# A change to a kernel

A Trainium2 kernel in Tile. Each change is traced through the code before it is run; then its result is given, and at the end why.

## The inputs

From the reference program:

~~~python
D_MODEL = 1024
BATCH = 1
SEQ = 512
DEPTH = 1
CTX_LEN = 256
GRID_W = 64
CONV_DIM = D_MODEL
CONV_K = 31
SSM_EXPAND = 2
SSM_INNER = SSM_EXPAND * D_MODEL
SSM_HEAD_DIM = 64
SSM_HEADS = SSM_INNER // SSM_HEAD_DIM
SSM_GROUPS = 8
SSM_HPG = SSM_HEADS // SSM_GROUPS
SSM_STATE = 128
SSM_CONV_K = 5
SSM_CHUNK = 128
SSM_GN = SSM_GROUPS * SSM_STATE
XBC_DIM = SSM_INNER + 2 * SSM_GN
D_FF = 4 * D_MODEL
N_BRANCH = 2
COL_XBC = 0
COL_DT = COL_XBC + XBC_DIM
COL_Z = COL_DT + 2 * SSM_HEADS
COL_GLU = COL_Z + SSM_INNER
COL_GATE = COL_GLU + 2 * CONV_DIM
PROJ_DIM = COL_GATE + N_BRANCH * D_MODEL
EPS = 1e-6
kernel_name = "hybrid_conformer_ssd_prefix_dit_block"
F32 = jnp.float32
_first_inputs = setup_inputs
_narrow_inputs = setup_inputs
~~~

The reference program's inputs, by name, type and shape:

~~~text
x: float32 [1, 512, 1024]
c: float32 [1, 1024]
ctx: float32 [1, 256, 1024]
c_ctx: float32 [1024]
w_ada: float32 [1, 1024, 6144]
b_ada: float32 [1, 6144]
norm1_w: float32 [1, 1024]
norm2_w: float32 [1, 1024]
w_in: float32 [1, 1024, 10304]
conv_dw_w: float32 [1, 31, 1024]
conv_dw_b: float32 [1, 1024]
conv_ln_w: float32 [1, 1024]
conv_ln_b: float32 [1, 1024]
w_conv_out: float32 [1, 1024, 1024]
b_conv_out: float32 [1, 1024]
ssm_conv_w: float32 [1, 5, 4096]
ssm_conv_b: float32 [1, 4096]
ssm_dt_bias: float32 [1, 2, 32]
ssm_a_log: float32 [1, 2, 32]
ssm_d: float32 [1, 32]
ssm_norm_w: float32 [1, 2048]
w_ssm_out: float32 [1, 2048, 1024]
w_o: float32 [1, 1024, 1024]
w_mlp1: float32 [1, 1024, 4096]
w_mlp2: float32 [1, 4096, 1024]
final_norm_w: float32 [1024]
~~~

## The kernel

This version passes the check below.

~~~python
from contextlib import ExitStack, contextmanager
import numpy as np
import concourse.bass as bass
import concourse.tile as tile
from concourse import mybir
F32 = mybir.dt.float32
F32R = mybir.dt.float32r
AF = mybir.ActivationFunctionType
ALU = mybir.AluOpType
P = 128
D = 1024
KT = 8
T = 512
TC = 256
HEADS = 32
G = 8
NCH = 4
EPS = 1e-6
ROW = 64
CK = 31
V_N1, V_N2, V_FN = 0, 8, 16
V_LNW, V_LNB, V_BCO, V_DWB = 24, 32, 40, 48
V_ADA = 56
V_SNW, V_D = 104, 120
V_SCB, V_SCW = 136, 168
V_DWW = V_SCW + 32 * 5
NV = V_DWW + 8 * CK
W_DT = 0
W_GRP = 1
W_GLU = W_GRP + 6 * G
W_GATE = W_GLU + 16
NW_IN = W_GATE + 16
GLU_AT = (0, 1, 2, 3, 5, 6)
ROWS_AT_START = ()
W_EARLY, CTX_AT, FOUR_EARLY = 200, 1, 0
GLU_LATER, TAPS_LATER, LATE_LATER, DT_LATER, LN_LATER = 100, 600, 300, 300, 100
def build(tc, xT, ctxT, cond, crow, wada1, wada2, vecs, hv, cst, w_in, w_co, w_so, w_o, w_1, w_2, outT):
    nc = tc.nc
    with ExitStack() as es:
        cp = es.enter_context(tc.tile_pool(name="cp", bufs=1))
        big = es.enter_context(tc.tile_pool(name="big", bufs=4))
        wp = es.enter_context(tc.tile_pool(name="wp", bufs=2))
        tp = es.enter_context(tc.tile_pool(name="tp", bufs=2))
        dr = es.enter_context(tc.tile_pool(name="dr", bufs=1, space=bass.MemoryType.DRAM))
        pp = es.enter_context(tc.tile_pool(name="pp", bufs=3, space=bass.MemoryType.PSUM))
        V = cp.tile([P, NV], F32, name="V")
        C = cp.tile([P, 4, P], F32, name="C")
        ident, ones, mask_f, mask_b = (C[:, i, :] for i in range(4))
        def bigt(name, dt=F32, shape=(P, KT, T)):
            return big.tile(list(shape), dt, name=name, tag="big")
        def tmp(name="t0", dt=F32, n=T):
            return tp.tile([P, n], dt, name=name, tag="M", bufs=3)
        def acct(name):
            return cp.tile([P, T], F32, name=name, tag="acc", bufs=2)
        def vcol(i):
            return V[:, i:i + 1]
        @contextmanager
        def later(n):
            tc.cur_priority += n
            yield
            tc.cur_priority -= n
        def load_raw(src):
            raw = wp.tile([P, KT, P], F32, name="raw", tag="raw", bufs=2)
            nc.sync.dma_start(raw, src)
            return raw
        def load_w(src, hi=None, lo=None, early=W_EARLY):
            with later(-early):
                raw = load_raw(src)
                if hi is None:
                    hi = wp.tile([P, KT, P], F32R, name="whi", tag="whi")
                    lo = wp.tile([P, KT, P], F32R, name="wlo", tag="wlo")
                nc.scalar.copy(hi, raw)
                nc.vector.tensor_tensor(lo, raw, hi, ALU.subtract)
            return hi, lo
        def gemm(ps, w, rhs, start=True, stop=True, t0=0, t1=None):
            whi, wlo = w
            rhi, rlo = rhs
            ps = ps[:, t0:t1]
            for k in range(KT):
                nc.tensor.matmul(ps, lhsT=whi[:, k, :], rhs=rhi[:, k, t0:t1], start=start and k == 0, stop=False)
                nc.tensor.matmul(ps, lhsT=whi[:, k, :], rhs=rlo[:, k, t0:t1], start=False, stop=False)
                nc.tensor.matmul(ps, lhsT=wlo[:, k, :], rhs=rhi[:, k, t0:t1], start=False, stop=stop and k == KT - 1)
        psum_pools = [pp]
        turn = [0]
        def ps_big(n=T):
            pool = psum_pools[turn[0] % len(psum_pools)]
            turn[0] += 1
            return pool.tile([P, T], F32, name="ps", tag="ps")[:, :n]
        def split(v, hi, lo):
            nc.scalar.copy(hi, v)
            nc.vector.tensor_tensor(lo, v, hi, ALU.subtract)
        def rsqrt_mean(ps, n, cnt, name, pool=None):
            v = tp.tile([P, n], F32, name="rv", tag="Cd", bufs=3)
            nc.vector.tensor_scalar(v, ps, 1.0 / cnt, EPS, ALU.mult, ALU.add)
            r0 = tp.tile([P, n], F32, name="r0", tag="Cd", bufs=3)
            nc.scalar.activation(r0, v, AF.Sqrt)
            nc.vector.reciprocal(r0, r0)
            q = tp.tile([P, n], F32, name="rq", tag="Cd", bufs=3)
            nc.vector.tensor_tensor(q, r0, r0, ALU.mult)
            nc.vector.tensor_tensor(q, q, v, ALU.mult)
            nc.vector.tensor_scalar(q, q, -0.5, 1.5, ALU.mult, ALU.add)
            r = (pool or tp).tile([P, n], F32, name=name, tag=name if pool else "Z", bufs=1 if pool else 2)
            nc.vector.tensor_tensor(r, r0, q, ALU.mult)
            return r
        def allsum(acc, n, pool):
            s = pool.tile([P, T], F32, name="sum", tag="pm")[:, :n]
            nc.tensor.matmul(s, lhsT=ones, rhs=acc, start=True, stop=True)
            return s
        def rsqrt_rows(parts, n, cnt, pool, out=None):
            nch = n // P
            s = pool.tile([P, T], F32, name="rows", tag="pm")
            for i, part in enumerate(parts):
                for c in range(nch):
                    nc.tensor.matmul(
                        s[:, c:c + 1], lhsT=part[:, c * P:(c + 1) * P], rhs=ones[:, 0:1],
                        start=i == 0 and c == 0, stop=i == len(parts) - 1, skip_group_check=True)
            v, r, q = (tp.tile([P, nch], F32, name="rt", tag=f"rt{i}", bufs=2) for i in range(3))
            nc.vector.tensor_scalar(v, s[:, :nch], 1.0 / cnt, EPS, ALU.mult, ALU.add)
            nc.scalar.activation(r, v, AF.Sqrt)
            nc.vector.reciprocal(r, r)
            nc.vector.tensor_tensor(q, r, r, ALU.mult)
            nc.vector.tensor_tensor(q, q, v, ALU.mult)
            nc.vector.tensor_scalar(q, q, -0.5, 1.5, ALU.mult, ALU.add)
            nc.vector.tensor_tensor(r, r, q, ALU.mult)
            dg = tp.tile([P, nch, P], F32, name="dg", tag="Cd", bufs=3)
            nc.vector.tensor_tensor(
                dg, ident.unsqueeze(1).broadcast_to([P, nch, P]), r.unsqueeze(2).broadcast_to([P, nch, P]), ALU.mult)
            o = pool.tile([P, T], F32, name="spread", tag="pm")[:, :n]
            nc.tensor.matmul(o, lhsT=ones, rhs=dg.rearrange("p c t -> p (c t)"), start=True, stop=True)
            if out is not None:
                nc.scalar.copy(out, o)
                return out
            return o
        hh, hl = bigt("hh", F32R), bigt("hl", F32R)
        hc = bigt("hc", F32R, (P, 2, KT, TC))
        rh = (hh, hl)
        rc_ = (hc[:, 0], hc[:, 1])
        mod = cp.tile([P, 48, 2], F32, name="mod")
        sc = cp.tile([P, KT, 32], F32, name="sc")
        inner = ExitStack()
        py = inner.enter_context(tc.tile_pool(name="py", bufs=2, space=bass.MemoryType.PSUM))
        pm = inner.enter_context(tc.tile_pool(name="pm", bufs=3, space=bass.MemoryType.PSUM))
        with tc.tile_pool(name="st", bufs=1) as st:
            x_sb = st.tile([P, KT, T], F32, name="x_sb")
            c_sb = st.tile([P, KT, TC], F32, name="c_sb")
            nc.sync.dma_start(sc, cond)
            for k in range(0, KT, 2):
                nc.sync.dma_start(x_sb[:, k:k + 2], xT[:, k:k + 2])
            nc.sync.dma_start(V[:, :V_SNW], vecs[:, :V_SNW])
            nc.sync.dma_start(C[:, :2], cst[:, :2])
            nc.scalar.activation(sc, sc, AF.Silu)
            def stat(src, n, name):
                acc = st.tile([P, n], F32, name="acc_" + name)
                nc.scalar.activation(acc, src[:, 0, :], AF.Square)
                for k in range(1, KT):
                    q = tmp("sq")[:, :n]
                    nc.scalar.activation(q, src[:, k, :], AF.Square)
                    nc.vector.tensor_tensor(acc, acc, q, ALU.add)
                if name in ROWS_AT_START:
                    return rsqrt_rows([acc], n, D, pm, st.tile([P, n], F32, name=name))
                return rsqrt_mean(allsum(acc, n, pm), n, D, name, st)
            def enter(src, r, n, m, k, hi, lo):
                a = tmp("xr")[:, :n]
                nc.vector.tensor_tensor(a, src[:, k, :], r, ALU.mult)
                s1, s0 = mod[:, 8 + k, m:m + 1], mod[:, k, m:m + 1]
                nc.scalar.activation(hi, a, AF.Identity, bias=s0, scale=s1)
                nc.vector.tensor_scalar(a, a, s1, s0, ALU.mult, ALU.add)
                nc.vector.tensor_tensor(lo, a, hi, ALU.subtract)
            rx = stat(x_sb, T, "rx")
            wd = bigt("wd", F32R, (P, 2, KT, P))
            for i in range(4):
                blk = st.tile([P, KT, 512], F32, name="ablk", tag="ablk", bufs=2)
                for k in range(0, KT, 2):
                    nc.sync.dma_start(blk[:, k:k + 2], wada1[i, :, k:k + 2])
                if i == 0:
                    w_dt = load_w(w_in[W_DT], wd[:, 0], wd[:, 1], early=0)
                if i == 1:
                    w_b0 = load_w(w_in[W_GRP], early=0)
                if i == CTX_AT:
                    nc.sync.dma_start(c_sb, ctxT)
                if i == 2:
                    w_c0 = load_w(w_in[W_GRP + 1], early=0)
                ps = pm.tile([P, T], F32, name="aps", tag="pm")
                for k in range(KT):
                    for j in range(4):
                        nc.tensor.matmul(
                            ps[32 * j:32 * j + 32, 0:P], lhsT=sc[:, k, :], rhs=blk[:, k, j * P:(j + 1) * P],
                            start=k == 0, stop=k == KT - 1)
                rows = tp.tile([P, P], F32, name="arow", tag="arow", bufs=1)
                nc.scalar.copy(rows, ps[:, :P])
                pt = pm.tile([P, T], F32, name="apt", tag="pm")
                nc.tensor.transpose(pt[:, :P], rows, ident)
                ptv = pt[:, :P].rearrange("p (j m) -> p j m", m=32)
                for j, c in enumerate((2 * i, 2 * i + 1, 8 + 2 * i, 9 + 2 * i)):
                    nc.vector.tensor_scalar(mod[:, c, :], ptv[:, j, 0:2], vcol(V_ADA + c), None, ALU.add)
                for k in (2 * i, 2 * i + 1):
                    s1 = mod[:, 8 + k, :]
                    nc.vector.tensor_scalar(s1, s1, 1.0, vcol(V_N1 + k), ALU.add, ALU.mult)
                    enter(x_sb, rx, T, 0, k, hh[:, k, :], hl[:, k, :])
                if i == CTX_AT:
                    rc = stat(c_sb, TC, "rc")
            nc.sync.dma_start(V[:, V_SNW:], vecs[:, V_SNW:])
            for k in range(KT):
                enter(c_sb, rc, TC, 1, k, hc[:, 0, k, :], hc[:, 1, k, :])
        H2 = 2 * HEADS
        nc.sync.dma_start(C[:, 2:], cst[:, 2:])
        hvs = cp.tile([P, 2], F32, name="hvs")
        nc.sync.dma_start(hvs, hv)
        cfT = cp.tile([P, NCH, H2], F32, name="cfT")
        dtT = cp.tile([P, NCH, H2], F32, name="dtT")
        wgT = cp.tile([P, NCH + 2, H2], F32, name="wgT")
        decb = cp.tile([P, H2, 3], F32, name="decb")
        s_cf = dr.tile([H2, 2, T], F32, name="s_cf")
        s_dec = dr.tile([H2, 3], F32, name="s_dec")
        s_y = dr.tile([2 * KT, P, T], F32, name="s_y")
        conv = bigt("conv")
        def dt_gemm():
            ps, pc = (py.tile([P, T], F32, name="ps", tag="py")[:, :n] for n in (T, TC))
            gemm(ps, w_dt, rh)
            gemm(pc, w_dt, rc_)
            return ps, pc
        def dt_part(ps, pc):
            L = 3 * P
            v, a, u, z, z2 = (
                spool.tile([P, L], F32, name="d" + tag, tag=tag, bufs=1) for tag in ("xw0", "xw1", "xd0", "xd1", "hst"))
            d2 = conv.rearrange("p k t -> p (k t)")[:, :5 * L].rearrange("p (k t) -> p k t", t=L)
            dt_, wg, one, cf, ecf = (d2[:, i, :] for i in range(5))
            q4 = [slice(32 * i, 32 * i + 32) for i in range(4)]
            for i in (0, 2):
                nc.scalar.activation(v[q4[i]], ps[q4[i], :L], AF.Identity, bias=hvs[q4[i], 0:1])
                nc.scalar.activation(v[q4[i + 1], :P], ps[q4[i + 1], L:], AF.Identity, bias=hvs[q4[i + 1], 0:1])
                nc.scalar.activation(v[q4[i + 1], P:], pc[q4[i + 1]], AF.Identity, bias=hvs[q4[i + 1], 0:1])
            nc.vector.scalar_tensor_tensor(a, v, -1.0, v, ALU.mult, ALU.max)
            nc.scalar.activation(u, a, AF.Exp, scale=-1.0)
            nc.vector.tensor_scalar(a, u, 2.0, None, ALU.add)
            nc.vector.reciprocal(a, a)
            nc.vector.tensor_tensor(z, u, a, ALU.mult)
            nc.vector.tensor_tensor(z2, z, z, ALU.mult)
            nc.vector.tensor_scalar(u, z2, 1.0 / 15, None, ALU.mult)
            for n in (13, 11, 9, 7, 5, 3):
                nc.vector.scalar_tensor_tensor(u, u, 1.0 / n, z2, ALU.add, ALU.mult)
            nc.vector.scalar_tensor_tensor(u, u, 1.0, z, ALU.add, ALU.mult)
            nc.vector.tensor_scalar(v, v, 0.0, None, ALU.max)
            nc.vector.scalar_tensor_tensor(dt_, u, 2.0, v, ALU.mult, ALU.add)
            ea = tp.tile([P, 1], F32, name="ea", bufs=1)
            nc.scalar.activation(ea, hvs[:, 1:2], AF.Exp)
            nc.vector.tensor_scalar(z, dt_, ea, -1.0, ALU.mult, ALU.mult)
            f, b = slice(0, 64), slice(64, P)
            nc.vector.memset(one, 1.0)
            for rows, c in ((f, P), (q4[0], 2 * P), (b, P - 1), (q4[2], 2 * P - 1)):
                nc.vector.memset(one[rows, c:c + 1], 0.0)
            nc.vector.tensor_tensor_scan(cf[f], one[f], z[f], 0.0, ALU.mult, ALU.add)
            nc.vector.tensor_tensor_scan(cf[b][:, ::-1], one[b][:, ::-1], z[b][:, ::-1], 0.0, ALU.mult, ALU.add)
            ends = tp.tile([P, 3], F32, name="ends", bufs=1)
            for rows, i, c in ((f, 0, P - 1), (b, 0, 0), (q4[0], 1, 2 * P - 1), (q4[1], 1, L - 1), (b, 1, P),
                               (f, 2, L - 1), (q4[2], 2, 2 * P), (q4[3], 2, P)):
                nc.vector.tensor_copy(ends[rows, i:i + 1], cf[rows, c:c + 1])
            dec = tp.tile([P, 3], F32, name="dec", bufs=1)
            nc.scalar.activation(dec, ends, AF.Exp)
            for i in range(3):
                o = slice(i * P, (i + 1) * P)
                nc.scalar.activation(wg[:, o], cf[:, o], AF.Exp, bias=ends[:, i:i + 1], scale=-1.0)
            nc.vector.tensor_tensor(wg, wg, dt_, ALU.mult)
            nc.scalar.activation(ecf, cf, AF.Exp)
            for i, src in enumerate((cf, ecf)):
                for d in range(2):
                    o = slice(d * HEADS, (d + 1) * HEADS)
                    nc.sync.dma_start(s_cf[o, i, :L], src[q4[2 * d]])
                    nc.sync.dma_start(s_cf[o, i, L:], src[q4[2 * d + 1], :P])
            nc.sync.dma_start(s_dec[:HEADS], dec[q4[0]])
            for s, (rows, i) in enumerate(((q4[3], 0), (q4[2], 2), (q4[2], 1))):
                nc.sync.dma_start(s_dec[HEADS:, s:s + 1], dec[rows, i:i + 1])
            nc.sync.dma_start(decb, s_dec.unsqueeze(0).broadcast_to([P, H2, 3]))
            for src, dst in ((wg, wgT), (cf, cfT), (dt_, dtT)):
                pt = pm.tile([P, T], F32, name="dtp", tag="pm")
                for c in range(3):
                    nc.tensor.transpose(pt[:, c * P:(c + 1) * P], src[:, c * P:(c + 1) * P], ident)
                pv = pt[:, :L].rearrange("p (c d w h) -> p c d w h", c=3, d=2, w=2)
                dv = dst.rearrange("p c (d h) -> p c d h", d=2)
                nc.scalar.copy(dv[:, :3], pv[:, :, :, 0])
                n = dst.shape[1] - 3
                nc.scalar.copy(dv[:, 3:], pv[:, :n, :, 1])
        spool = inner.enter_context(tc.tile_pool(name="sp", bufs=2))
        def xbc(slot, ch, ctx_too, tag, bufs, w=None):
            w = w or load_w(w_in[slot])
            n = T + TC if ctx_too else T
            o = spool.tile([P, n], F32, name=tag, tag=tag, bufs=bufs)
            parts = [(ps_big(), 0, T, rh)]
            if ctx_too:
                parts.append((ps_big(TC), T, TC, rc_))
            for ps, off, L, rhs in parts:
                gemm(ps, w, rhs)
                oo = o[:, off:off + L]
                nc.scalar.activation(oo, ps, AF.Identity, bias=vcol(V_SCB + ch), scale=vcol(V_SCW + 5 * ch + 2))
                for j in (0, 1, 3, 4):
                    d = j - 2
                    lo, hi = max(0, -d), L - max(0, d)
                    nc.vector.scalar_tensor_tensor(
                        oo[:, lo:hi], ps[:, lo + d:hi + d], vcol(V_SCW + 5 * ch + j), oo[:, lo:hi], ALU.mult, ALU.add)
            nc.scalar.activation(o, o, AF.Silu)
            return o
        yacc = acct("yacc")
        cacc = acct("cacc")
        def proj(g):
            s = W_GRP + 6 * g
            Bt = xbc(s, 16 + g, True, "Bt", 2, None if g else w_b0)
            Ct = xbc(s + 1, 24 + g, False, "Ct", 2, None if g else w_c0)
            X = [xbc(s + 2 + j, 2 * g + j, True, "Xt", 4) for j in range(2)]
            Z = []
            for j in range(2):
                w = load_w(w_in[s + 4 + j])
                ps = ps_big()
                gemm(ps, w, rh)
                z = tp.tile([P, T], F32, name="Z", tag="Z", bufs=2)
                nc.scalar.activation(z, ps, AF.Silu)
                Z.append(z)
            return Bt, Ct, X, Z
        def bc(ap, shape):
            return ap.unsqueeze(len(shape) - 1).broadcast_to(shape)
        def ssd(g, Bt, Ct, X, Z):
            ch = lambda t, c: t[:, c * P:(c + 1) * P]
            cps = pm.tile([P, T], F32, name="cps", tag="pm")
            for c in range(NCH):
                nc.tensor.matmul(ch(cps, c), lhsT=ch(Bt, c), rhs=ch(Ct, c), start=True, stop=True)
            cbm = []
            for m in (mask_f, mask_b):
                t = spool.tile([P, NCH, P], F32, name="cbm", tag=f"cbm{len(cbm)}", bufs=1)
                nc.vector.tensor_tensor(
                    t, cps.rearrange("p (c q) -> p c q", q=P), m.unsqueeze(1).broadcast_to([P, NCH, P]), ALU.mult)
                cbm.append(t)
            Bk = spool.tile([P, 6 * P], F32, name="Bk", tag="Bk", bufs=1)
            for c0, n in ((0, 4), (4, 2)):
                pt = pm.tile([P, T], F32, name="bps", tag="pm")
                for c in range(n):
                    nc.tensor.transpose(ch(pt, c), ch(Bt, c0 + c), ident)
                nc.scalar.copy(Bk[:, c0 * P:(c0 + n) * P], pt[:, :n * P])
            xd = [spool.tile([P, NCH, 4, 64], F32, name=f"xd{d}", tag=f"xd{d}", bufs=1) for d in range(2)]
            xw = [spool.tile([P, 5, 4, 64], F32, name=f"xw{d}", tag=f"xw{d}", bufs=1) for d in range(2)]
            wi = [lambda c: c if c < 3 else c - 1, lambda c: c - 1]
            hs = lambda d: slice(d * HEADS + 4 * g, d * HEADS + 4 * g + 4)
            for c0 in (4, 0, 2):
                pt = pm.tile([P, T], F32, name="xps", tag="pm")
                for c in range(2):
                    for j in range(2):
                        nc.tensor.transpose(
                            pt[:, c * 256 + j * P:c * 256 + (j + 1) * P], ch(X[j], c0 + c), ident)
                ptv = pt.rearrange("p (c h e) -> p c h e", c=2, h=4)
                def scaled(dst, src, scal):
                    nc.vector.tensor_tensor(dst, src, bc(scal, [P, src.shape[1], 4, 64]), ALU.mult)
                for d in range(2):
                    lo = c0 + 1 if (d == 1 and c0 == 0) else c0
                    hi = c0 + 1 if (d == 0 and c0 == 2) else c0 + 2
                    scaled(xw[d][:, wi[d](lo):wi[d](hi - 1) + 1], ptv[:, lo - c0:hi - c0], wgT[:, lo:hi, hs(d)])
                    if c0 < 4:
                        scaled(xd[d][:, c0:c0 + 2], ptv, dtT[:, c0:c0 + 2, hs(d)])
            hst = spool.tile([P, NCH, 2, 256], F32, name="hst", tag="hst", bufs=1)
            def states(chunks):
                ps = pm.tile([P, T], F32, name="sps", tag="pm")
                for d in range(2):
                    for i, c in enumerate(chunks[d]):
                        nc.tensor.matmul(
                            ps[:, d * 256:(d + 1) * 256], lhsT=ch(Bk, c),
                            rhs=xw[d][:, wi[d](c)].rearrange("p h e -> p (h e)"),
                            start=i == 0, stop=i == len(chunks[d]) - 1)
                return ps
            nc.scalar.copy(hst[:, 0].rearrange("p d e -> p (d e)"), states(((4, 5), (4, 5))))
            for s in range(NCH - 1):
                ps = states(((s,), (3 - s,)))
                nxt = hst[:, s + 1].rearrange("p d (h e) -> p d h e", h=4)
                cur = hst[:, s].rearrange("p d (h e) -> p d h e", h=4)
                dv = decb.rearrange("p (d h) c -> p d h c", d=2)[:, :, 4 * g:4 * g + 4, s]
                nc.vector.tensor_tensor(nxt, cur, bc(dv, [P, 2, 4, 64]), ALU.mult)
                nc.vector.tensor_tensor(nxt, nxt, ps.rearrange("p (d h e) -> p d h e", d=2, h=4), ALU.add)
            for j in range(2):
                yps = py.tile([P, T], F32, name="yps", tag="py")
                for d in range(2):
                    Ms, Cs = [], []
                    for r in range(2):
                        hd = d * HEADS + 4 * g + 2 * j + r
                        cb_ = spool.tile([P, 2, T], F32, name="cfb", tag="cfb", bufs=3)
                        nc.sync.dma_start(cb_, s_cf[hd].unsqueeze(0).broadcast_to([P, 2, T]))
                        e = tp.tile([P, T], F32, name="e", tag="e", bufs=2)
                        for c in range(NCH):
                            nc.scalar.activation(
                                ch(e, c), cb_[:, 0, c * P:(c + 1) * P], AF.Relu, bias=cfT[:, c, hd:hd + 1], scale=-1.0)
                        nc.scalar.activation(e, e, AF.Exp, scale=-1.0)
                        M = tp.tile([P, T], F32, name="M", tag="M", bufs=3)
                        nc.vector.tensor_tensor(M, e, cbm[d].rearrange("p c q -> p (c q)"), ALU.mult)
                        Cd = tp.tile([P, T], F32, name="Cd", tag="Cd", bufs=3)
                        CD_ENG.tensor_tensor(Cd, Ct, cb_[:, 1, :], ALU.mult)
                        Ms.append(M)
                        Cs.append(Cd)
                    for c in range(NCH):
                        for k in range(2):
                            for r in range(2):
                                o = yps[64 * r:64 * r + 64, c * P:(c + 1) * P]
                                hr = 2 * j + r
                                if k == 0:
                                    nc.tensor.matmul(o, lhsT=xd[d][:, c, hr, :], rhs=ch(Ms[r], c),
                                                     start=d == 0 and c == 0, stop=False, skip_group_check=True)
                                else:
                                    s = c if d == 0 else 3 - c
                                    nc.tensor.matmul(o, lhsT=hst[:, s, d, hr * 64:hr * 64 + 64], rhs=ch(Cs[r], c),
                                                     start=False, stop=d == 1, skip_group_check=True)
                t = 2 * g + j
                yt = tp.tile([P, T], F32, name="yt", tag="yt", bufs=2)
                nc.vector.scalar_tensor_tensor(yt, X[j][:, :T], vcol(V_D + t), yps, ALU.mult, ALU.add)
                nc.vector.tensor_tensor(yt, yt, Z[j], ALU.mult)
                nc.sync.dma_start(s_y[t], yt)
                if t == 0:
                    nc.scalar.activation(yacc, yt, AF.Square)
                else:
                    q = spool.tile([P, T], F32, name="ysq", tag="ysq", bufs=1)
                    nc.scalar.activation(q, yt, AF.Square)
                    nc.gpsimd.tensor_tensor(yacc, yacc, q, ALU.add)
        def glu(t, pool, tag):
            wb = load_w(w_in[W_GLU + 2 * t])
            pb = ps_big()
            gemm(pb, wb, rh)
            sg = pool.tile([P, T], F32, name="sg", tag=tag, bufs=2)
            nc.scalar.activation(sg, pb, AF.Sigmoid)
            wa = load_w(w_in[W_GLU + 2 * t + 1])
            pa = ps_big()
            gemm(pa, wa, rh)
            nc.vector.tensor_tensor(sg, sg, pa, ALU.mult)
            return t, sg
        def taps(t, sg):
            u = sg.rearrange("p (r w) -> p r w", w=ROW)
            o = conv[:, t, :].rearrange("p (r w) -> p r w", w=ROW)
            wv = lambda j: vcol(V_DWW + t * CK + j)
            nc.scalar.activation(conv[:, t, :], sg, AF.Identity, bias=vcol(V_DWB + t), scale=wv(CK // 2))
            for j in range(CK):
                d = j - CK // 2
                if d == 0:
                    continue
                lo, hi = max(0, -d), ROW - max(0, d)
                nc.vector.scalar_tensor_tensor(
                    o[:, :, lo:hi], u[:, :, lo + d:hi + d], wv(j), o[:, :, lo:hi], ALU.mult, ALU.add)
            if t == 0:
                nc.scalar.copy(cacc, conv[:, 0, :])
            else:
                nc.gpsimd.tensor_tensor(cacc, cacc, conv[:, t, :], ALU.add)
        CD_ENG = nc.gpsimd
        dps = dt_gemm()
        with later(DT_LATER):
            dt_part(*dps)
        cur = proj(0)
        for g in range(G):
            ssd(g, *cur)
            if g + 1 < G:
                cur = proj(g + 1)
            if g in GLU_AT:
                with later(GLU_LATER):
                    q = glu(GLU_AT.index(g), spool, "sg")
                with later(TAPS_LATER):
                    taps(*q)
        late = list(range(len(GLU_AT), KT))
        inner.close()
        b2 = es.enter_context(tc.tile_pool(name="b2", bufs=5))
        p2 = es.enter_context(tc.tile_pool(name="p2", bufs=4, space=bass.MemoryType.PSUM))
        pm = es.enter_context(tc.tile_pool(name="pm2", bufs=1, space=bass.MemoryType.PSUM))
        def big2(name, dt=F32, shape=(P, KT, T)):
            return b2.tile(list(shape), dt, name=name, tag="b2")
        gs = big2("gs")
        gc = big2("gc")
        yh, yl = [], []
        def y_split(i):
            yh.append(big2(f"yh{i}", F32R))
            yl.append(bigt("yl1", F32R) if i else big2("yl0", F32R))
            for k in range(KT):
                y = tp.tile([P, T], F32, name="yr", tag="yt")
                nc.sync.dma_start(y, s_y[8 * i + k])
                nc.scalar.activation(yh[i][:, k, :], y, AF.Copy, scale=vcol(V_SNW + 8 * i + k))
                nc.vector.scalar_tensor_tensor(
                    yl[i][:, k, :], y, vcol(V_SNW + 8 * i + k), yh[i][:, k, :], ALU.mult, ALU.subtract)
        def gate(dst, base, t):
            w = load_w(w_in[W_GATE + base + t])
            ps = ps_big()
            gemm(ps, w, rh)
            nc.scalar.activation(dst[:, t, :], ps, AF.Sigmoid)
        for t in late:
            q = glu(t, tp, "e")
            with later(LATE_LATER):
                taps(*q)
        psum_pools[:] = [pp, p2]
        ry = rsqrt_mean(allsum(yacc, T, pm), T, 2 * D, "ry")
        gate(gs, 8, 0)
        y_split(0)
        y_split(1)
        for t in range(1, KT):
            gate(gs, 8, t)
        for t in range(KT):
            gate(gc, 0, t)
        with later(LN_LATER):
            sm = allsum(cacc, T, pm)
            mean = tp.tile([P, T], F32, name="mean", tag="e")
            nc.scalar.activation(mean, sm, AF.Identity, scale=1.0 / D)
            vacc = acct("vacc")
            for t in range(KT):
                nc.vector.tensor_tensor(conv[:, t, :], conv[:, t, :], mean, ALU.subtract)
                if t == 0:
                    nc.scalar.activation(vacc, conv[:, t, :], AF.Square)
                else:
                    q = tmp("sq")
                    nc.scalar.activation(q, conv[:, t, :], AF.Square)
                    nc.vector.tensor_tensor(vacc, vacc, q, ALU.add)
            rl = rsqrt_mean(allsum(vacc, T, pm), T, D, "rl")
            ch_, cl_ = bigt("ch", F32R), bigt("cl", F32R)
            for t in range(KT):
                q = conv[:, t, :]
                nc.vector.tensor_tensor(q, q, rl, ALU.mult)
                nc.scalar.activation(q, q, AF.Silu, bias=vcol(V_LNB + t), scale=vcol(V_LNW + t))
                split(q, ch_[:, t, :], cl_[:, t, :])
        crs = []
        for i in range(2):
            r = tp.tile([P, T], F32, name="crs", tag="e")
            nc.sync.dma_start(r, crow[:, i * T:(i + 1) * T].broadcast_to([P, T]))
            nc.scalar.activation(r, r, AF.Silu)
            crs.append(r)
        def ada_col(c):
            for i in range(2):
                h = tp.tile([P, T], F32, name="aw", tag="yt")
                nc.sync.dma_start(h, wada2[c - 16, :, i * T:(i + 1) * T])
                nc.vector.tensor_tensor_reduce(
                    h, h, crs[i], 1.0, mod[:, c, 1:2] if i else vcol(V_ADA + c), ALU.mult, ALU.add, mod[:, c, 1 - i:2 - i])
        for j in range(KT):
            ps = ps_big()
            for i in range(2):
                w = load_w(w_so[i, j])
                gemm(ps, w, (yh[i], yl[i]), start=i == 0, stop=i == 1)
            nc.vector.tensor_tensor(gs[:, j, :], gs[:, j, :], ry, ALU.mult)
            nc.vector.tensor_tensor(gs[:, j, :], gs[:, j, :], ps, ALU.mult)
            for c in (16 + j, 24 + j, 32 + j):
                ada_col(c)
        mh, ml = big2("mh", F32R), big2("ml", F32R)
        for j in range(KT):
            w = load_w(w_co[j])
            ps = ps_big()
            gemm(ps, w, (ch_, cl_))
            q = tmp("uc")
            nc.vector.scalar_tensor_tensor(q, ps, vcol(V_BCO + j), gc[:, j, :], ALU.add, ALU.mult)
            nc.vector.tensor_tensor(q, q, gs[:, j, :], ALU.add)
            split(q, mh[:, j, :], ml[:, j, :])
        x1 = big2("x1")
        nc.sync.dma_start(x1, xT)
        HALF = ((0, 256), (256, 512))
        def four_w(srcs, hpool, lpool, name):
            hi = hpool(name + "h", F32R, (P, 4, KT, P))
            lo = lpool(name + "l", F32R, (P, 4, KT, P))
            return [load_w(srcs[j], hi[:, j], lo[:, j], early=FOUR_EARLY) for j in range(4)]
        def residual(j, ps, gcol, a, b):
            nc.vector.scalar_tensor_tensor(
                x1[:, j, a:b], ps[:, a:b], mod[:, gcol + j, 0:1], x1[:, j, a:b], ALU.mult, ALU.add)
        nacc = acct("nacc")
        def sumsq(j, a, b):
            if j == 0:
                nc.scalar.activation(nacc[:, a:b], x1[:, j, a:b], AF.Square)
                return None
            q = tmp("sq")
            nc.scalar.activation(q[:, a:b], x1[:, j, a:b], AF.Square)
            if j == KT - 1:
                return q
            nc.vector.tensor_tensor(nacc[:, a:b], nacc[:, a:b], q[:, a:b], ALU.add)
        def with_norm(srcs, rhs, gcol, keep, finish):
            for j in range(4):
                w = load_w(srcs[j])
                ps = ps_big()
                gemm(ps, w, rhs)
                residual(j, ps, gcol, 0, T)
                sumsq(j, 0, T)
            keep = keep()
            for a, b in HALF:
                for j in range(4, KT):
                    ps = ps_big()
                    gemm(ps, keep[j - 4], rhs, t0=a, t1=b)
                    residual(j, ps, gcol, a, b)
                    q = sumsq(j, a, b)
                finish(a, b, rsqrt_rows([nacc[:, a:b], q[:, a:b]], b - a, D, pm))
        for k in range(KT):
            s1 = mod[:, 32 + k, 0:1]
            nc.vector.tensor_scalar(s1, s1, 1.0, vcol(V_N2 + k), ALU.add, ALU.mult)
        h2h, h2l = bigt("h2h", F32R), bigt("h2l", F32R)
        def modulate(a, b, r):
            for k in range(KT):
                q = tmp("xr")[:, a:b]
                s1, s0 = mod[:, 32 + k, 0:1], mod[:, 24 + k, 0:1]
                nc.vector.tensor_tensor(q, x1[:, k, a:b], r, ALU.mult)
                nc.scalar.activation(h2h[:, k, a:b], q, AF.Identity, bias=s0, scale=s1)
                nc.vector.tensor_scalar(q, q, s1, s0, ALU.mult, ALU.add)
                nc.vector.tensor_tensor(h2l[:, k, a:b], q, h2h[:, k, a:b], ALU.subtract)
        first = []
        def keep_o():
            keep = four_w(w_o[4:], bigt, big2, "wo")
            first.extend(load_w(w_1[t], early=FOUR_EARLY) for t in range(2))
            first.extend(four_w(w_1[2:6], big2, bigt, "w1"))
            return keep
        with_norm(w_o, (mh, ml), 16, keep_o, modulate)
        for q in range(4):
            gh, gl = bigt("gh", F32R), big2("gl", F32R)
            for t in range(KT):
                w = q == 0 and t < 6 and first[t] or load_w(w_1[q * KT + t])
                ps = ps_big()
                if q == 0 and t < 6:
                    for a, b in HALF:
                        gemm(ps, w, (h2h, h2l), t0=a, t1=b)
                else:
                    gemm(ps, w, (h2h, h2l))
                r = tmp("relu")
                nc.scalar.activation(r, ps, AF.Relu)
                nc.vector.tensor_tensor(r, r, r, ALU.mult)
                split(r, gh[:, t, :], gl[:, t, :])
                if q == 0:
                    ada_col(40 + t)
            if q < 3:
                for j in range(KT):
                    w = load_w(w_2[q, j])
                    ps = ps_big()
                    gemm(ps, w, (gh, gl))
                    residual(j, ps, 40, 0, T)
        def write(a, b, r):
            for k in range(KT):
                nc.vector.scalar_tensor_tensor(
                    x1[:, k, a:b], x1[:, k, a:b], vcol(V_FN + k), r, ALU.mult, ALU.mult)
                nc.sync.dma_start(outT[:, k, a:b], x1[:, k, a:b])
        with_norm(w_2[3], (gh, gl), 40, lambda: four_w(w_2[3, 4:], bigt, big2, "w2"), write)
def _layout(inp):
    c = np.ascontiguousarray
    def vec(a):
        return a.reshape(-1, P).T
    def wtiles(w):
        k, n = w.shape
        return c(w.reshape(k // P, P, n // P, P).transpose(2, 1, 0, 3))
    w_in = inp["w_in"][0]
    XBC = 4096
    heads = np.repeat(np.arange(64).reshape(2, 1, 32), 2, axis=1).reshape(-1)
    tiles = [w_in[:, XBC:XBC + 64][:, heads]]
    zb = XBC + 64
    col = lambda o: w_in[:, o:o + P]
    for g in range(G):
        tiles += [col(2048 + P * g), col(3072 + P * g), col(256 * g), col(256 * g + P),
                  col(zb + 256 * g), col(zb + 256 * g + P)]
    gb = zb + 2048
    for t in range(KT):
        tiles += [col(gb + D + P * t), col(gb + P * t)]
    tiles += [col(gb + 2 * D + P * t) for t in range(16)]
    w_ada = inp["w_ada"][0]
    order = [j for i in range(4) for j in (2 * i, 2 * i + 1, 8 + 2 * i, 9 + 2 * i)]
    wa = np.stack([w_ada[:, j * P:(j + 1) * P] for j in order]).reshape(4, 4, KT, P, P)
    cond = np.zeros((P, KT, 32), w_in.dtype)
    cond[:, :, 0] = vec(inp["c"][0])
    cond[:, :, 1] = vec(inp["c_ctx"])
    vecs = [vec(inp["norm1_w"][0]), vec(inp["norm2_w"][0]), vec(inp["final_norm_w"]),
            vec(inp["conv_ln_w"][0]), vec(inp["conv_ln_b"][0]), vec(inp["b_conv_out"][0]), vec(inp["conv_dw_b"][0]),
            vec(inp["b_ada"][0]), vec(inp["ssm_norm_w"][0]), vec(np.repeat(inp["ssm_d"][0], 64)), vec(inp["ssm_conv_b"][0]),
            inp["ssm_conv_w"][0].reshape(5, 32, P).transpose(2, 1, 0).reshape(P, -1),
            inp["conv_dw_w"][0].reshape(CK, 8, P).transpose(2, 1, 0).reshape(P, -1)]
    i = np.arange(P)
    cst = np.stack([np.eye(P), np.ones((P, P)), i[:, None] <= i[None, :], i[:, None] >= i[None, :]], 1)
    return {
        "xT": c(inp["x"][0].T.reshape(KT, P, T).transpose(1, 0, 2)),
        "ctxT": c(inp["ctx"][0].T.reshape(KT, P, TC).transpose(1, 0, 2)),
        "cond": cond,
        "crow": c(inp["c"]),
        "wada1": c(wa.transpose(0, 3, 2, 1, 4).reshape(4, P, KT, 512)),
        "wada2": c(w_ada[:, 2 * D:].T.reshape(32, P, D)),
        "vecs": c(np.concatenate(vecs, 1)),
        "hv": c(np.stack([inp["ssm_dt_bias"][0].reshape(-1), inp["ssm_a_log"][0].reshape(-1)], 1)[heads]),
        "cst": c(cst.astype(np.float32)),
        "w_in": c(np.stack([t.reshape(KT, P, P).transpose(1, 0, 2) for t in tiles])),
        "w_co": wtiles(inp["w_conv_out"][0]),
        "w_so": c(inp["w_ssm_out"][0].reshape(2, KT, P, 8, P).transpose(0, 3, 2, 1, 4)),
        "w_o": wtiles(inp["w_o"][0]),
        "w_1": wtiles(inp["w_mlp1"][0]),
        "w_2": c(inp["w_mlp2"][0].reshape(4, KT, P, 8, P).transpose(0, 3, 2, 1, 4)),
    }
def kernel(**inputs):
    import concourse.bacc as bacc
    from concourse.bass_utils import run_bass_kernel_spmd
    arrays = _layout({k: np.asarray(v) for k, v in inputs.items()})
    nc = bacc.Bacc("TRN2", target_bir_lowering=False, num_devices=1)
    args = {}
    feeds = {}
    for name, a in arrays.items():
        feeds[f"in_{name}_dram"] = a
        args[name] = nc.dram_tensor(f"in_{name}_dram", a.shape, mybir.dt.from_np(a.dtype), kind="ExternalInput").ap()
    args["outT"] = nc.dram_tensor("out_0_dram", (P, KT, T), F32, kind="ExternalOutput").ap()
    with tile.TileContext(nc) as tc:
        build(tc, **args)
    r = run_bass_kernel_spmd(nc, [feeds], core_ids=[0])
    o = r.results[0]["out_0_dram"]
    return np.ascontiguousarray(o.transpose(1, 0, 2).reshape(D, T).T)[None]
~~~

## The check

Each version is built for the chip and then run in the instruction-level simulator with its race detector on. The run must end, and the outputs must be finite and agree with the reference within bounds. A version can fail by a data race, a semaphore race, a deadlock, NaN or inf, wrong values, a read of memory that it has not written, or a refusal by the build. The simulator fills memory that was never written with NaN and refuses most reads of bytes that still belong to an earlier tile. Tile gives a tile its slot at its first write; tiles of one tag take their slots in the order in which the code first writes them, while other ready work may be reordered; a deadlock over slots is found when the kernel is built.

## Change 1, to the kernel above

~~~diff
--- before.py
+++ after.py
@@ -32,7 +32,9 @@
 NW_IN = W_GATE + 16
 GLU_AT = (0, 1, 2, 3, 5, 6)
 ROWS_AT_START = ()
-W_EARLY, CTX_AT, FOUR_EARLY = 200, 1, 0
+W_EARLY, CTX_AT, FOUR_EARLY = 300, 1, 0
+CD_BUFS, E_BUFS, CF_BUFS = 3, 3, 3
+STT = True
 GLU_LATER, TAPS_LATER, LATE_LATER, DT_LATER, LN_LATER = 100, 600, 300, 300, 100
 def build(tc, xT, ctxT, cond, crow, wada1, wada2, vecs, hv, cst, w_in, w_co, w_so, w_o, w_1, w_2, outT):
     nc = tc.nc
@@ -206,7 +208,7 @@
         nc.sync.dma_start(C[:, 2:], cst[:, 2:])
         hvs = cp.tile([P, 2], F32, name="hvs")
         nc.sync.dma_start(hvs, hv)
-        cfT = cp.tile([P, NCH, H2], F32, name="cfT")
+        ncfT = cp.tile([P, NCH, H2], F32, name="ncfT")
         dtT = cp.tile([P, NCH, H2], F32, name="dtT")
         wgT = cp.tile([P, NCH + 2, H2], F32, name="wgT")
         decb = cp.tile([P, H2, 3], F32, name="decb")
@@ -222,7 +224,7 @@
         def dt_part(ps, pc):
             L = 3 * P
             v, a, u, z, z2 = (
-                spool.tile([P, L], F32, name="d" + tag, tag=tag, bufs=1) for tag in ("xw0", "xw1", "xd0", "xd1", "hst"))
+                spool.tile([P, L], F32, name="d" + tag, tag=tag, bufs=1) for tag in ("xw0", "xw1", "xt", "ysq", "hst"))
             d2 = conv.rearrange("p k t -> p (k t)")[:, :5 * L].rearrange("p (k t) -> p k t", t=L)
             dt_, wg, one, cf, ecf = (d2[:, i, :] for i in range(5))
             q4 = [slice(32 * i, 32 * i + 32) for i in range(4)]
@@ -271,15 +273,16 @@
             for s, (rows, i) in enumerate(((q4[3], 0), (q4[2], 2), (q4[2], 1))):
                 nc.sync.dma_start(s_dec[HEADS:, s:s + 1], dec[rows, i:i + 1])
             nc.sync.dma_start(decb, s_dec.unsqueeze(0).broadcast_to([P, H2, 3]))
-            for src, dst in ((wg, wgT), (cf, cfT), (dt_, dtT)):
+            for src, dst in ((wg, wgT), (cf, ncfT), (dt_, dtT)):
                 pt = pm.tile([P, T], F32, name="dtp", tag="pm")
                 for c in range(3):
                     nc.tensor.transpose(pt[:, c * P:(c + 1) * P], src[:, c * P:(c + 1) * P], ident)
                 pv = pt[:, :L].rearrange("p (c d w h) -> p c d w h", c=3, d=2, w=2)
                 dv = dst.rearrange("p c (d h) -> p c d h", d=2)
-                nc.scalar.copy(dv[:, :3], pv[:, :, :, 0])
+                sign = -1.0 if dst is ncfT else 1.0
+                nc.scalar.activation(dv[:, :3], pv[:, :, :, 0], AF.Copy, scale=sign)
                 n = dst.shape[1] - 3
-                nc.scalar.copy(dv[:, 3:], pv[:, :n, :, 1])
+                nc.scalar.activation(dv[:, 3:], pv[:, :n, :, 1], AF.Copy, scale=sign)
         spool = inner.enter_context(tc.tile_pool(name="sp", bufs=2))
         def xbc(slot, ch, ctx_too, tag, bufs, w=None):
             w = w or load_w(w_in[slot])
@@ -334,7 +337,7 @@
                 for c in range(n):
                     nc.tensor.transpose(ch(pt, c), ch(Bt, c0 + c), ident)
                 nc.scalar.copy(Bk[:, c0 * P:(c0 + n) * P], pt[:, :n * P])
-            xd = [spool.tile([P, NCH, 4, 64], F32, name=f"xd{d}", tag=f"xd{d}", bufs=1) for d in range(2)]
+            xt = spool.tile([P, NCH, 4, 64], F32, name="xt", tag="xt", bufs=1)
             xw = [spool.tile([P, 5, 4, 64], F32, name=f"xw{d}", tag=f"xw{d}", bufs=1) for d in range(2)]
             wi = [lambda c: c if c < 3 else c - 1, lambda c: c - 1]
             hs = lambda d: slice(d * HEADS + 4 * g, d * HEADS + 4 * g + 4)
@@ -351,8 +354,8 @@
                     lo = c0 + 1 if (d == 1 and c0 == 0) else c0
                     hi = c0 + 1 if (d == 0 and c0 == 2) else c0 + 2
                     scaled(xw[d][:, wi[d](lo):wi[d](hi - 1) + 1], ptv[:, lo - c0:hi - c0], wgT[:, lo:hi, hs(d)])
-                    if c0 < 4:
-                        scaled(xd[d][:, c0:c0 + 2], ptv, dtT[:, c0:c0 + 2, hs(d)])
+                if c0 < 4:
+                    nc.scalar.copy(xt[:, c0:c0 + 2], ptv)
             hst = spool.tile([P, NCH, 2, 256], F32, name="hst", tag="hst", bufs=1)
             def states(chunks):
                 ps = pm.tile([P, T], F32, name="sps", tag="pm")
@@ -373,35 +376,45 @@
                 nc.vector.tensor_tensor(nxt, nxt, ps.rearrange("p (d h e) -> p d h e", d=2, h=4), ALU.add)
             for j in range(2):
                 yps = py.tile([P, T], F32, name="yps", tag="py")
-                for d in range(2):
-                    Ms, Cs = [], []
-                    for r in range(2):
+                Ms, Cs = [], ([], [])
+                for r in range(2):
+                    for d in range(2):
                         hd = d * HEADS + 4 * g + 2 * j + r
-                        cb_ = spool.tile([P, 2, T], F32, name="cfb", tag="cfb", bufs=3)
+                        cb_ = spool.tile([P, 2, T], F32, name="cfb", tag="cfb", bufs=CF_BUFS)
                         nc.sync.dma_start(cb_, s_cf[hd].unsqueeze(0).broadcast_to([P, 2, T]))
-                        e = tp.tile([P, T], F32, name="e", tag="e", bufs=2)
+                        e = (spool if d else tp).tile([P, T], F32, name="e", tag="e" if d else "M", bufs=E_BUFS if d else 3)
                         for c in range(NCH):
                             nc.scalar.activation(
-                                ch(e, c), cb_[:, 0, c * P:(c + 1) * P], AF.Relu, bias=cfT[:, c, hd:hd + 1], scale=-1.0)
-                        nc.scalar.activation(e, e, AF.Exp, scale=-1.0)
-                        M = tp.tile([P, T], F32, name="M", tag="M", bufs=3)
-                        nc.vector.tensor_tensor(M, e, cbm[d].rearrange("p c q -> p (c q)"), ALU.mult)
-                        Cd = tp.tile([P, T], F32, name="Cd", tag="Cd", bufs=3)
+                                ch(e, c), cb_[:, 0, c * P:(c + 1) * P], AF.Exp, bias=ncfT[:, c, hd:hd + 1])
+                        nc.vector.scalar_tensor_tensor(
+                            e, e, 1.0, cbm[d].rearrange("p c q -> p (c q)"), ALU.min, ALU.mult)
+                        if d == 0 or not STT:
+                            for c in range(NCH):
+                                nc.scalar.activation(ch(e, c), ch(e, c), AF.Copy, scale=dtT[:, c, hd:hd + 1])
+                        if d == 0:
+                            M = e
+                        elif not STT:
+                            nc.vector.tensor_tensor(M, M, e, ALU.add)
+                        else:
+                            for c in range(NCH):
+                                nc.vector.scalar_tensor_tensor(
+                                    ch(M, c), ch(e, c), dtT[:, c, hd:hd + 1], ch(M, c), ALU.mult, ALU.add)
+                        Cd = (spool if d else tp).tile([P, T], F32, name="Cd", tag="Cd", bufs=CD_BUFS if d else 3)
                         CD_ENG.tensor_tensor(Cd, Ct, cb_[:, 1, :], ALU.mult)
-                        Ms.append(M)
-                        Cs.append(Cd)
+                        Cs[d].append(Cd)
+                    Ms.append(M)
+                for k in range(3):
                     for c in range(NCH):
-                        for k in range(2):
-                            for r in range(2):
-                                o = yps[64 * r:64 * r + 64, c * P:(c + 1) * P]
-                                hr = 2 * j + r
-                                if k == 0:
-                                    nc.tensor.matmul(o, lhsT=xd[d][:, c, hr, :], rhs=ch(Ms[r], c),
-                                                     start=d == 0 and c == 0, stop=False, skip_group_check=True)
-                                else:
-                                    s = c if d == 0 else 3 - c
-                                    nc.tensor.matmul(o, lhsT=hst[:, s, d, hr * 64:hr * 64 + 64], rhs=ch(Cs[r], c),
-                                                     start=False, stop=d == 1, skip_group_check=True)
+                        for r in range(2):
+                            o = yps[64 * r:64 * r + 64, c * P:(c + 1) * P]
+                            hr = 2 * j + r
+                            if k == 2:
+                                nc.tensor.matmul(o, lhsT=xt[:, c, hr, :], rhs=ch(Ms[r], c),
+                                                 start=False, stop=True, skip_group_check=True)
+                            else:
+                                s = 3 - c if k else c
+                                nc.tensor.matmul(o, lhsT=hst[:, s, k, hr * 64:hr * 64 + 64], rhs=ch(Cs[k][r], c),
+                                                 start=k == 0 and c == 0, stop=False, skip_group_check=True)
                 t = 2 * g + j
                 yt = tp.tile([P, T], F32, name="yt", tag="yt", bufs=2)
                 nc.vector.scalar_tensor_tensor(yt, X[j][:, :T], vcol(V_D + t), yps, ALU.mult, ALU.add)
~~~

### Trace

1. The hunks in order.
- Constants: `W_EARLY` goes from 200 to 300; `CD_BUFS, E_BUFS, CF_BUFS` are all 3; `STT = True`.
- `cfT` becomes `ncfT`, same shape [P, 4, 64].
- `dt_part`: scratch `u` and `z` move from tags "xd0"/"xd1" to "xt"/"ysq".
- The transposed copies become `AF.Copy` with `scale=sign`, with -1.0 for `ncfT`.
- `ssd`: two `xd` tiles become one `xt` tile, [P, 4, 4, 64]. The scaled writes become one ScalarE copy from PSUM.
- `ssd` inner loop: r outside d; Exp directly; min and mask on VectorE; dt applied to the decay matrix; both directions summed into `M`. `e` and `Cd` for d=1 come from `spool`; `e` for d=0 uses tag "M" of `tp`. The matmuls run k=0,1 (states) and then k=2 (one `xt` product).

2. Algebra of the decay. Before: `AF.Relu` with bias cf_k and scale -1, then Exp with scale -1, which gives exp(min(0, cf_q - cf_k)). After: `AF.Exp, bias=ncfT[:, c, hd:hd + 1]` gives exp(cf_q - cf_k), and `e, e, 1.0, cbm..., ALU.min, ALU.mult` clamps at 1 and multiplies by the masked C·B. Since exp is monotone, min(exp(a), 1) = exp(min(a, 0)). The values are the same.

3. Can the new Exp overflow? For a masked pair, such as k=127, q=0 in direction 0, cf_q - cf_k is the positive sum of |dt·A| over the chunk. Above about 88 the fp32 result is +inf, and the printed inputs do not give `ssm_a_log` or the dt bias. If inf appears, min(inf, 1) is 1, and `cbm` is 0 there, so the product is 0. The clamp comes before the mask, so inf·0 is never formed. Every later reader sees finite data. What remains is only whether a transient inf in scratch `e` is itself reported; no printed line decides that.

4. Is dt applied on the right index? Before, `xd[d]` had x[k, e]·dt[k], with token k on partitions. Now `M` has k on partitions and q along the free dimension. `dtT[:, c, hd:hd + 1]` is a [P, 1] scalar for token k of chunk c. For g=0, j=0, r=0: d=0 gives hd=0, and d=1 gives hd=32. For g=7, j=1, r=1: 31 and 63. For d=0 ScalarE scales `e` in place; for d=1 `ch(e, c)·dt + ch(M, c)` adds into M. Both directions used the same x, so x·(M_f dt_f + M_b dt_b) is the old sum. The identity holds.

5. Who writes `ncfT`, and with what sign? The tuple `(cf, ncfT)` feeds the transpose; `sign = -1.0 if dst is ncfT else 1.0` covers both copies, the first three chunks and chunk 3 (n = 4 - 3 = 1). `wgT` and `dtT` keep 1.0. All four chunks are written before `ssd(0)` reads them, and no reader of `cfT` remains. ScalarE computes func(scale·in + bias), so Copy with -1 negates. Closed.

6. `xt` coverage. Loop order is c0 = 4, 0, 2. At 4, `if c0 < 4` is false; at 0, chunks 0–1 are written; at 2, chunks 2–3. The matmul reads `xt[:, c, hr, :]` for c 0–3 and hr 0–3. `ptv` is [P, 2, 4, 64], as is the destination slice. ScalarE may read PSUM. Every byte has a writer.

7. Accumulation in `yps`, one bank. For r=0 (partitions 0–63) and r=1 (64–127) the quadrants differ. Start is set at k=0, c=0 once per r. The Trainium skill's PSUM page says first_mm clears the bits of the whole bank over the written quadrants, and later matmuls without it overwrite where the bit is clear. So (k=0, c=1..3) overwrite, and k=1 and k=2 add. Could another column's matmul go ahead of the start? At k=0, c=0 needs `hst[:, 0]` and `Cs[0][r]`; c=1 needs the same `Cs` and the later `hst[:, 1]`. k=1, c=3 also uses state 0, but needs `Cs[1][r]`, written after `Cs[0][r]` on the same GpSimd queue. The start comes first in the code. State indices: k=0 uses c, k=1 uses 3-c, as before. Closed.

8. Slots. Tag "M" in `tp` has 3: two live per j until the k=2 matmuls, so the fourth tile waits on the first j's matmuls, which need nothing from it. `tp` "Cd": two per j of 3; `spool` "Cd": two per j of 3. `spool` "e": each ends at its `M` addition. "cfb": four per j through 3 slots, each ending after its Exp reads and its Cd product. Taking r=0 d=0, r=0 d=1, r=1 d=0, r=1 d=1, no first write waits on a later tile of its own tag. No cycle.

9. Scratch tags in `dt_part`. "xt" and "ysq" have bufs=1, and their [P, 384] tiles are 1536 B. `u` and `z` have their last reads inside `dt_part` (the scans for `z`). `ssd(0)` writes `xt` afterwards, and "ysq" is first needed at t=1. `dt_part` does not wait on those later tiles. `spool` exists before the call of `dt_part`. No cycle.

10. Space in bytes per partition, with 32-byte rounding. `cp`: 2304 + 2048 + 4096 + 384 + 1024 + 32 + 1024 + 1024 + 1536 + 768 = 14240. `big` 65536. `wp` 24576. `tp`: 6144 + 6144 + 4096 + 192 + 512 + 96 + 4096 + 4096 = 25376 ("e" stays, for the late glu). `spool`: 6144 + 4096 + 12288 + 4096 + 3072 + 4096 + 10240 + 8192 + 12288 + 6144 + 6144 + 2048 + 4096 = 82944. Total 212672. The Trainium skill's SBUF page gives 224 KiB less 16 KiB, or about 212,800. It fits by about 150 B. The second phase, with `b2` at 81920 in place of `spool`, is 211648, unchanged. The fit is tight; small fixed reservations beyond those stated cannot be seen.

11. `W_EARLY` 300 alters only priorities of weight loads. Their tags "raw", "whi" and "wlo" are still first written in code order, so the slot sequence is unchanged.

12. Operand legality. `scalar_tensor_tensor` takes two fp32 SBUF tensors with an immediate or a [P, 1] scalar, all starting at partition 0. GpSimd's new `Cd` is in SBUF. The in-place updates have identical input and output patterns. Nothing is refused.

13. Weighing. No certain fault was found. The riskiest new access is the unclamped Exp, closed by `ALU.min, ALU.mult` before any sum. The leftover risks are a transient inf being reported and the margin of about 150 bytes. The forecast is a pass.

Verdict before the run: it passes the check (chance of passing: 77 in 100).

### Result

The version produced NaN or inf.

~~~text
NonfiniteError: dt.float32@cfb_977_set:[[1024, 128], [1, 128]]_acted has 5898 nonfinite elements, 35.99853515625%
~~~

## Trying a fix

Step 3 found it and left open whether scratch is checked. It is: `cfb_977` is a `cb_`, step 1024 is 2·512, and 5898 of 128·128 elements is 35.99853515625%. The new Exp overflows; `ALU.min` must bound its argument, not its result.

~~~diff
--- before.py
+++ after.py
@@ -385,6 +385,7 @@
                         e = (spool if d else tp).tile([P, T], F32, name="e", tag="e" if d else "M", bufs=E_BUFS if d else 3)
                         for c in range(NCH):
-                            nc.scalar.activation(
-                                ch(e, c), cb_[:, 0, c * P:(c + 1) * P], AF.Exp, bias=ncfT[:, c, hd:hd + 1])
+                            nc.vector.tensor_scalar(
+                                ch(e, c), cb_[:, 0, c * P:(c + 1) * P], ncfT[:, c, hd:hd + 1], 0.0, ALU.add, ALU.min)
+                        nc.scalar.activation(e, e, AF.Exp)
                         nc.vector.scalar_tensor_tensor(
                             e, e, 1.0, cbm[d].rearrange("p c q -> p (c q)"), ALU.min, ALU.mult)
~~~

Each chunk now forms min(cf_q - cf_k, 0) before Exp, so `e` lies in [0, 1]; the later `ALU.min` with 1.0 is harmless. The add of a [P, 1] scalar followed by an immediate is a form that `dt_part` already uses. No tile, tag or byte is added, and `cb_` keeps the same life. What remains is a fault further on that the stopped run could not reach; the matmul order and slots recount cleanly. Chance of passing: 90 in 100.

The patched version passed the check.

The run confirms that bounding the exponent before Exp ends the failure, and that no second fault shows in the check; the patched version was not run on a chip. It is a cure: no overflow is formed. It gives up the one-pass Exp with its bias, adding a VectorE step and an order between VectorE and ScalarE, and leaves `ALU.min` with 1.0 redundant. By the algebra, `AF.Relu` before Exp, on ScalarE, would have bounded the exponent too, but with +cf as its bias and scale -1 in both, as before the change, not with `ncfT`. One sentence above is inexact: `dt_part` uses a [P, 1] scalar followed by an immediate with `ALU.mult` twice, not with an add.

## Why change 1 failed

The rule that decides the case is the check's own: "NaN or inf" fails a version, and the message applies it to the result of a single activation. A clamp in a later VectorE instruction comes too late for it, however finite the product. Before the change `AF.Relu` with bias cf and scale -1 kept the exponent at or below 0 for masked pairs too.

On a chip, by the code, min(inf, 1) = 1 times a zero mask is 0, so only the checker objects. That is not run, and the Trainium skill gives exp's result for infinite inputs, not for finite overflow.

The trace in hindsight. Step 3 stopped short at its end. It found the overflow and the masked pair, then said of a reported transient inf "no printed line decides that". The check lists "NaN or inf" as a failure without limiting it to outputs, which pointed to a failure; the message settles it. Step 13 kept a reported transient inf as a leftover risk, yet called the unclamped Exp closed by `ALU.min, ALU.mult` and forecast a pass, although the Exp result is written before that line runs.

The removed lines were a second sign: `AF.Relu` ahead of Exp bounded the exponent in the passing kernel, and step 2 proved only equality of the final values.

Step 7 leans on `Cs[0][r]` preceding `Cs[1][r]` on GpSimd, an order the code's sequence alone does not fix, since ready work of different tags may be reordered; the patched version keeps that matmul order and passes. It also keeps the tiles of step 10, whose total recounts to 212672 and whose margin to about 150 bytes, and it builds.

To carry over. When a change moves a clamp from before an Exp to after it, bound the Exp's argument over masked elements too. A simulator that refuses a nonfinite activation result fails the intermediate even where the final product is finite.
